# Position of the overflow-block bookkeeping within the expert pipeline of the mixture layer

A Trainium2 kernel in Tile, reviewed for correctness before it was run.

## The reference

~~~python
import jax
import jax.numpy as jnp
from jax import lax
import numpy as np
D_MODEL = 1024
BATCH = 1
SEQ = 512
DEPTH = 1
HEAD_DIM = 64
A_HEADS = 8
A_KV_HEADS = 2
B_HEADS = 8
B_KV_HEADS = 2
WINDOW = 128
BLOCK = 128
GRID_W = 64
ROPE_THETA = 10000.0
N_EXPERTS = 32
TOP_K = 4
D_FF = 1024
MOE_BLOCK = 128
SWIGLU_LIMIT = 7.0
SWIGLU_ALPHA = 1.702
LN_EPS = 1e-5
RMS_EPS = 1e-6
NEG_INF = -1e30
DN_ALPHA = (2.0 * DEPTH) ** 0.25
DN_BETA = (8.0 * DEPTH) ** -0.25
A_Q = A_HEADS * HEAD_DIM
A_KV = A_KV_HEADS * HEAD_DIM
B_Q = B_HEADS * HEAD_DIM
B_KV = B_KV_HEADS * HEAD_DIM
IN_SPLITS = (A_Q, A_KV, A_KV, B_Q, B_KV, B_KV, D_MODEL, D_MODEL)
IN_WIDTH = sum(IN_SPLITS)
IN_OFFSETS = tuple(int(o) for o in np.cumsum(IN_SPLITS)[:-1])
ALIBI_SLOPES = tuple(2.0 ** (-8.0 * (h + 1) / A_HEADS) for h in range(A_HEADS))
kernel_name = "hybrid_window_grid_attn_moe_deepnorm"
def layer_norm(x, g, b):
    xf = x.astype(jnp.float32)
    mu = jnp.mean(xf, -1, keepdims=True)
    var = jnp.mean(jnp.square(xf - mu), -1, keepdims=True)
    y = (xf - mu) * lax.rsqrt(var + LN_EPS) * g.astype(jnp.float32) + b.astype(jnp.float32)
    return y.astype(x.dtype)
def rms_norm(x, g):
    xf = x.astype(jnp.float32)
    y = xf * lax.rsqrt(jnp.mean(xf * xf, -1, keepdims=True) + RMS_EPS) * g.astype(jnp.float32)
    return y.astype(x.dtype)
def rope_1d(xs, pos):
    dim = xs.shape[-1]
    half = dim // 2
    inv = ROPE_THETA ** (-jnp.arange(half, dtype=jnp.float32) * (2.0 / dim))
    ang = pos.astype(jnp.float32)[:, None] * inv[None, :]
    cos = jnp.cos(ang)[None, :, None, :]
    sin = jnp.sin(ang)[None, :, None, :]
    x1 = xs[..., :half].astype(jnp.float32)
    x2 = xs[..., half:].astype(jnp.float32)
    return jnp.concatenate([x1 * cos - x2 * sin, x2 * cos + x1 * sin], -1)
def axial_rope(x, row, col):
    half = x.shape[-1] // 2
    y = jnp.concatenate([rope_1d(x[..., :half], row), rope_1d(x[..., half:], col)], -1)
    return y.astype(x.dtype)
def window_attention(q, k, v, sink):
    bsz, seq, n_heads, hd = q.shape
    n_kv = k.shape[2]
    grp = n_heads // n_kv
    nb = seq // BLOCK
    qb = q.reshape(bsz, nb, BLOCK, n_kv, grp, hd)
    def band(t):
        tp = jnp.pad(t, ((0, 0), (BLOCK, BLOCK), (0, 0), (0, 0)))
        tp = tp.reshape(bsz, nb + 2, BLOCK, n_kv, hd)
        return jnp.concatenate([tp[:, :-2], tp[:, 1:-1], tp[:, 2:]], axis=2)
    kb = band(k)
    vb = band(v)
    s = jnp.einsum('bnqkgd,bnskd->bnkgqs', qb, kb).astype(jnp.float32) * (hd ** -0.5)
    blk = jnp.arange(nb)[:, None] * BLOCK
    q_pos = blk + jnp.arange(BLOCK)[None, :]
    k_pos = blk - BLOCK + jnp.arange(3 * BLOCK)[None, :]
    dist_i = jnp.abs(q_pos[:, :, None] - k_pos[:, None, :])
    valid = (dist_i <= WINDOW) & (k_pos[:, None, :] >= 0) & (k_pos[:, None, :] < seq)
    dist = dist_i.astype(jnp.float32)
    slopes = jnp.asarray(ALIBI_SLOPES, jnp.float32).reshape(n_kv, grp)
    bias = jnp.where(valid[:, None, None], -slopes[None, :, :, None, None] * dist[:, None, None], NEG_INF)
    s = s + bias[None]
    sk = sink.astype(jnp.float32).reshape(1, 1, n_kv, grp, 1, 1)
    m = jnp.maximum(jnp.max(s, -1, keepdims=True), sk)
    p = jnp.exp(s - m)
    p = p / (jnp.sum(p, -1, keepdims=True) + jnp.exp(sk - m))
    o = jnp.einsum('bnkgqs,bnskd->bnqkgd', p.astype(v.dtype), vb)
    return o.reshape(bsz, seq, n_heads * hd)
def grid_attention(q, k, v):
    bsz, seq, n_heads, hd = q.shape
    n_kv = k.shape[2]
    grp = n_heads // n_kv
    nb = seq // BLOCK
    q_blocks = jnp.moveaxis(q.reshape(bsz, nb, BLOCK, n_kv, grp, hd), 1, 0)
    def one_block(qi):
        s = jnp.einsum('bqkgd,bskd->bkgqs', qi, k).astype(jnp.float32) * (hd ** -0.5)
        p = jax.nn.softmax(s, axis=-1)
        return jnp.einsum('bkgqs,bskd->bqkgd', p.astype(v.dtype), v)
    o = lax.map(one_block, q_blocks)
    return jnp.moveaxis(o, 0, 1).reshape(bsz, seq, n_heads * hd)
def token_mixer(h, w_in, a_sink, b_q_norm, b_k_norm, w_branch_a, w_branch_b, w_out):
    bsz, seq, _ = h.shape
    qa, ka, va, qg, kg, vg, ga, gb = jnp.split(h @ w_in, IN_OFFSETS, axis=-1)
    def heads(t):
        return t.reshape(bsz, seq, -1, HEAD_DIM)
    out_a = window_attention(heads(qa), heads(ka), heads(va), a_sink) @ w_branch_a
    rows = seq // GRID_W
    t = jnp.arange(rows * GRID_W)
    row = t // GRID_W
    col = t % GRID_W
    q_b = axial_rope(rms_norm(heads(qg), b_q_norm), row, col)
    k_b = axial_rope(rms_norm(heads(kg), b_k_norm), row, col)
    out_b = grid_attention(q_b, k_b, heads(vg)) @ w_branch_b
    merged = jax.nn.sigmoid(ga) * out_a + jax.nn.sigmoid(gb) * out_b
    return merged @ w_out
def routed_experts(t, w_router, b_router, w_gate, b_gate, w_up, b_up, w_down, b_down):
    n_tok, d = t.shape
    logits = (t @ w_router + b_router).astype(jnp.float32)
    top_v, top_i = lax.top_k(logits, TOP_K)
    top_w = jax.nn.softmax(top_v, axis=-1)
    n_slots = n_tok * TOP_K
    flat_e = top_i.reshape(-1)
    flat_tok = jnp.arange(n_slots) // TOP_K
    flat_w = top_w.reshape(-1)
    order = jnp.argsort(flat_e)
    e_sorted = flat_e[order]
    counts = jnp.bincount(flat_e, length=N_EXPERTS)
    padded = (counts + MOE_BLOCK - 1) // MOE_BLOCK * MOE_BLOCK
    start = jnp.cumsum(counts) - counts
    pad_end = jnp.cumsum(padded)
    pad_start = pad_end - padded
    dest = pad_start[e_sorted] + (jnp.arange(n_slots) - start[e_sorted])
    n_rows = n_slots + N_EXPERTS * MOE_BLOCK
    n_blocks = n_rows // MOE_BLOCK
    row_tok = jnp.zeros((n_rows,), jnp.int32).at[dest].set(flat_tok[order].astype(jnp.int32))
    row_w = jnp.zeros((n_rows,), jnp.float32).at[dest].set(flat_w[order])
    block_e = jnp.minimum(jnp.searchsorted(pad_end, jnp.arange(n_blocks) * MOE_BLOCK, side='right'), N_EXPERTS - 1)
    xs = t[row_tok].reshape(n_blocks, MOE_BLOCK, d)
    def expert_block(args):
        xb, e = args
        g = xb @ w_gate[e] + b_gate[e]
        u = xb @ w_up[e] + b_up[e]
        g = jnp.minimum(g, SWIGLU_LIMIT)
        u = jnp.clip(u, -SWIGLU_LIMIT, SWIGLU_LIMIT)
        act = g * jax.nn.sigmoid(SWIGLU_ALPHA * g) * (u + 1.0)
        return act @ w_down[e] + b_down[e]
    ys = lax.map(expert_block, (xs, block_e)).reshape(n_rows, d)
    out = jax.ops.segment_sum(ys.astype(jnp.float32) * row_w[:, None], row_tok, num_segments=n_tok)
    return out.astype(t.dtype)
def setup_inputs(seed: int = 0) -> dict:
    key = jax.random.key(seed)
    ks = jax.random.split(key, 24)
    def nrm(k, shape, scale):
        return jax.random.normal(k, shape, jnp.float32) * scale
    col_scale = jnp.concatenate([
        jnp.ones((A_Q + A_KV,), jnp.float32), jnp.full((A_KV,), DN_BETA, jnp.float32),
        jnp.ones((B_Q + B_KV,), jnp.float32), jnp.full((B_KV,), DN_BETA, jnp.float32),
        jnp.ones((2 * D_MODEL,), jnp.float32)])
    return {
        "x": nrm(ks[0], (BATCH, SEQ, D_MODEL), 1.0),
        "ln0_g": 1.0 + nrm(ks[1], (D_MODEL,), 0.02),
        "ln0_b": nrm(ks[2], (D_MODEL,), 0.02),
        "w_in": nrm(ks[3], (DEPTH, D_MODEL, IN_WIDTH), D_MODEL ** -0.5) * col_scale,
        "a_sink": nrm(ks[4], (DEPTH, A_HEADS), 0.5),
        "b_q_norm": 1.0 + nrm(ks[5], (DEPTH, HEAD_DIM), 0.02),
        "b_k_norm": 1.0 + nrm(ks[6], (DEPTH, HEAD_DIM), 0.02),
        "w_branch_a": nrm(ks[7], (DEPTH, A_Q, D_MODEL), A_Q ** -0.5),
        "w_branch_b": nrm(ks[8], (DEPTH, B_Q, D_MODEL), B_Q ** -0.5),
        "w_out": nrm(ks[9], (DEPTH, D_MODEL, D_MODEL), D_MODEL ** -0.5 * DN_BETA),
        "ln1_g": 1.0 + nrm(ks[10], (DEPTH, D_MODEL), 0.02),
        "ln1_b": nrm(ks[11], (DEPTH, D_MODEL), 0.02),
        "w_router": nrm(ks[12], (DEPTH, D_MODEL, N_EXPERTS), D_MODEL ** -0.5),
        "b_router": nrm(ks[13], (DEPTH, N_EXPERTS), 0.01),
        "w_gate": nrm(ks[14], (DEPTH, N_EXPERTS, D_MODEL, D_FF), D_MODEL ** -0.5),
        "b_gate": nrm(ks[15], (DEPTH, N_EXPERTS, D_FF), 0.01),
        "w_up": nrm(ks[16], (DEPTH, N_EXPERTS, D_MODEL, D_FF), D_MODEL ** -0.5 * DN_BETA),
        "b_up": nrm(ks[17], (DEPTH, N_EXPERTS, D_FF), 0.01),
        "w_down": nrm(ks[18], (DEPTH, N_EXPERTS, D_FF, D_MODEL), D_FF ** -0.5 * DN_BETA),
        "b_down": nrm(ks[19], (DEPTH, N_EXPERTS, D_MODEL), 0.01),
        "ln2_g": 1.0 + nrm(ks[20], (DEPTH, D_MODEL), 0.02),
        "ln2_b": nrm(ks[21], (DEPTH, D_MODEL), 0.02),
    }
def reference(x, ln0_g, ln0_b, w_in, a_sink, b_q_norm, b_k_norm, w_branch_a, w_branch_b, w_out,
              ln1_g, ln1_b, w_router, b_router, w_gate, b_gate, w_up, b_up, w_down, b_down,
              ln2_g, ln2_b):
    h = layer_norm(x, ln0_g, ln0_b)
    bsz, seq, d = h.shape
    for l in range(DEPTH):
        mix = token_mixer(h, w_in[l], a_sink[l], b_q_norm[l], b_k_norm[l],
                          w_branch_a[l], w_branch_b[l], w_out[l])
        h = layer_norm(DN_ALPHA * h + mix, ln1_g[l], ln1_b[l])
        ffn = routed_experts(h.reshape(bsz * seq, d), w_router[l], b_router[l], w_gate[l], b_gate[l],
                             w_up[l], b_up[l], w_down[l], b_down[l]).reshape(bsz, seq, d)
        h = layer_norm(DN_ALPHA * h + ffn, ln2_g[l], ln2_b[l])
    return h
_drawn_inputs = setup_inputs
def setup_inputs(seed=0):
    import zlib
    import numpy as np
    out = dict(_drawn_inputs(seed))
    spreads = {}
    factors = {'a_sink': 26.327,
     'b_q_norm': 8.0,
     'b_k_norm': 8.0,
     'w_branch_b': 2.699,
     'b_router': 4.655,
     'b_gate': 27.399,
     'b_up': 33.217,
     'b_down': 8.0,
     'ln2_g': 8.728,
     'ln2_b': 8.124}
    for name, (base, spread) in spreads.items():
        noise = np.random.default_rng([zlib.crc32(name.encode()), seed]).standard_normal(out[name].shape)
        drawn = base * np.exp(spread * noise) if base else spread * noise
        out[name] = jnp.asarray(drawn.astype(out[name].dtype))
    for name, factor in factors.items():
        out[name] = (out[name] * factor).astype(out[name].dtype)
    return out
~~~

## The kernel before

This version passed the check below.

Parts that the change does not touch are left out, as marked.

~~~python
import math
from contextlib import ExitStack
from itertools import chain
import concourse.bass as bass
import concourse.tile as tile
from concourse import mybir
from concourse._compat import with_exitstack
from concourse.bass import ds
F32 = mybir.dt.float32
F32R = mybir.dt.float32r
BF16 = mybir.dt.bfloat16
I32 = mybir.dt.int32
U32 = mybir.dt.uint32
AF = mybir.ActivationFunctionType
OP = mybir.AluOpType
AX = mybir.AxisListType
PSUM = bass.MemoryType.PSUM
DRAM = bass.MemoryType.DRAM
DM = 1024
T = 512
NT = T // 128
KT = DM // 128
HD = 64
NH = 8
NE = 32
ALPHA = 2.0 ** 0.25
SCALE = HD ** -0.5
SLOPES = [2.0 ** -(h + 1) for h in range(NH)]
LN_EPS = 1e-5
RMS_EPS = 1e-6
GLU_A = 1.702
GLU_MAX = GLU_A * 7.0 / (1.0 + math.exp(-GLU_A * 7.0))
BIG = 4096.0
NB = 24
C_ID, C_IE, C_KB, C_RK, C_CAP, C_P, C_PM, C_IH, C_PH, C_KC, C_END = 0, 128, 160, 192, 224, 256, 257, 259, 260, 261, 262
SMALL = {e: e in (1, 27, 30, 31) or 2 <= e <= 24 and e % 2 == 0 for e in range(NE)} | {"o": False}
CAP = [64 if SMALL[e] else 128 for e in range(NE)]
class Stream:
# ... lines 39 to 54 left out
    def load(self):
        while self.loaded < min(len(self.chunks), self.known) and self.free:
            c = self.chunks[self.loaded]
            pool, tag = c[3] = self.free.pop(0)
            raw = pool.tile([128, 2048], F32, name=tag, bufs=1)
            c[2] = raw.rearrange("p (a b) -> p a b", b=c[0][1])
            c[1](c[2])
            self.loaded += 1
    def pump(self, at):
        self.load()
        while self.split < len(self.halves) and self.split <= min(at + self.look, self.limit):
            c, view, make, last = self.halves[self.split]
            if c >= self.loaded:
# ... lines 68 to 94 left out
def hybrid_attention_moe(ctx: ExitStack, tc: tile.TileContext, x, ln0_g, ln0_b, w_in, a_sink, b_q_norm, b_k_norm,
# ... lines 96 to 102 left out
    def pool(name, **kw):
        p = tc.alloc_tile_pool(name=name, bufs=1, reuse_waits="tile", **kw)
# ... lines 105 to 111 left out
    dram = ctx.enter_context(tc.tile_pool(name="dram", bufs=1, space=DRAM))
# ... lines 113 to 119 left out
    def hl(shape):
        def make():
            return tuple(wp.tile([128, 1024], F32R, name=n, bufs=4).rearrange("p (a b) -> p a b", b=shape[1])
# ... lines 123 to 133 left out
    con = keep.tile([128, C_END], F32, name="con")
    ident = con[:, C_ID:C_ID + 128]
    acc = keep.tile([128, NT, DM], F32, name="acc")
# ... lines 137 to 139 left out
    rows = hd.tile([128, T], F32, name="kp", bufs=2)[:32, :128]
    for i, v in enumerate((ln0_g, ln0_b, ln1_g[0], ln1_b[0])):
        nc.sync.dma_start(rows[8 * i:8 * i + 8], v.rearrange("(k p) -> k p", p=128))
    sink = hd.tile([128, 2, NH], F32, name="sink")
# ... lines 144 to 204 left out
    Y = dram.tile([4 * T, DM], F32, name="Y")
# ... lines 206 to 222 left out
    def rstd_of(r, var, s, eps):
        n = list(r.shape)
        v, q = (keep.tile([128, 32], F32, name=f"nt{i}", bufs=2)[:, :math.prod(n[1:])] for i in range(2))
# ... lines 226 to 235 left out
    def row_stats(rows_, pool=keep):
        n = len(rows_)
        bs = pool.tile([128, n, 2, 6], F32, name="bst", bufs=2 if pool is keep else 1)
        mv = pool.tile([128, n, 2], F32, name="mv", bufs=2 if pool is keep else 1)
# ... lines 240 to 244 left out
    def ln_scale(mv, eps=LN_EPS, pool=keep):
        n = mv.shape[1]
        r = pool.tile([128, 2, n], F32, name="rstd", bufs=2 if pool is keep else 1)
# ... lines 248 to 250 left out
    def table(f):
        r = keep.tile([128, 1], F32, name="table", bufs=2)
# ... lines 253 to 255 left out
    hTH = h1.tile([128, KT, T], F32R, name="hTH")
    hTL = h1.tile([128, KT, T], F32R, name="hTL")
    identr = h1.tile([128, 128], F32R, name="identr")
    cols = hd.tile([128, 4, 8], F32, name="cols")
    cols1 = keep.tile([128, 2, 8], F32, name="cols1")
# ... lines 261 to 268 left out
    p = ps.tile([128, 32], F32, name="pp", bufs=2)
# ... lines 270 to 272 left out
    def h_turn(k):
        p = ps.tile([128, T], F32, name="s", bufs=3)
        for t in range(NT):
            nc.tensor.transpose(p[:, t * 128:(t + 1) * 128], acc[:, t, k * 128:(k + 1) * 128], ident)
        f = hd.tile([128, T], F32, name="P", bufs=4)
# ... lines 278 to 284 left out
    def proj_t(half, done):
        wh, wl = st.get(half)
        p = ps.tile([128, T], F32, name="pp", bufs=2)
# ... lines 288 to 293 left out
    def proj_k(halves, done, tag, bufs):
        p = [ps.tile([128, 2, 256], F32, name=tag, bufs=bufs) for _ in range(2)]
# ... lines 296 to 326 left out
    def att_scores(q, kk, pair, qb, banded, scale=None):
# ... lines 328 to 330 left out
        P, S, mx = [], [], hd.tile([128, 2], F32, name="mx", bufs=3)
        for i in range(2):
            h = 2 * pair + i
            s = ps.tile([128, T], F32, name="s", bufs=3)[:, :w]
# ... lines 335 to 337 left out
            e = hd.tile([128, T], F32, name="P", bufs=4)[:, :w]
# ... lines 339 to 346 left out
        nm = hd.tile([128, 2], F32, name="nm", bufs=3)
# ... lines 348 to 352 left out
        if banded:
            es = hd.tile([128, 2], F32, name="es", bufs=3)
            nc.vector.tensor_tensor(es, sink[:, 0, 2 * pair:2 * pair + 2], nm, op=OP.add)
        sm = hd.tile([128, 2], F32, name="sm", bufs=3)
# ... lines 357 to 369 left out
    def att_turn(banded, P, k0, k1, g):
        PT = []
        for i, e in enumerate(P):
            p = ps.tile([128, NT, 128], F32, name="pt", bufs=2)
            for b in range(k1 - k0):
                nc.tensor.transpose(p[:, b], e[:, b * 128:b * 128 + 128], ident)
            t = hd.tile([128, NT, 128], F32, name="PT", bufs=2)
# ... lines 377 to 387 left out
    def attention(q, kk, v, oT, banded, prep=None, scale=None):
        units = [(qb, pair) for qb in range(NT) for pair in range(4)]
        S, U, po = {}, {}, None
        for n in range(len(units) + 2):
# ... lines 392 to 399 left out
            if n >= 2:
                ob, pair = units[n - 2]
                if pair == 0:
                    po = ps.tile([128, 4, 128], F32, name="o")
# ... lines 404 to 408 left out
    def gates(halves, name, g):
        for c, half in enumerate(halves):
            def done(p):
                t = hd.tile([128, T], F32, name=f"{name}{c}")
# ... lines 413 to 415 left out
    kvA = h1.tile([128, 4, DM], F32R, name="kk").rearrange("p a (b c) -> p (a b) c", c=T)[:, :4]
    vA = hd.tile([128, NT, 128], F32, name="v")
    qA = h1.tile([128, NH, T], F32R, name="qs")
    oAB = [acc[:, 2 * i:2 * i + 2].rearrange("p a (b c) -> p (a b) c", c=T) for i in range(2)]
    def v_turn(vt):
        p2 = ps.tile([128, NT, 128], F32, name="s", bufs=3)
# ... lines 422 to 424 left out
    pv = [ps.tile([128, T], F32, name="pt", bufs=2) for _ in range(2)]
# ... lines 426 to 443 left out
    vt = hd.tile([128, T], F32, name="f", bufs=2)
# ... lines 445 to 452 left out
    dst = hd.tile([128, T], F32, name="tab")[:, :384]
    nc.gpsimd.dma_start(dst, dist)
    bias = [hd.tile([128, T], F32, name=f"gb{h}") for h in range(NH)]
    for h in range(NH):
        nc.vector.tensor_scalar(bias[h][:, :384], dst, -SLOPES[h] / SCALE, None, op0=OP.mult)
    zero = hd.tile([128, T], F32, name="u", bufs=1)
# ... lines 459 to 469 left out
    kvB = h1.tile([128, 4, DM], F32R, name="kk").rearrange("p a (b c) -> p (a b) c", c=T)[:, :4]
    vB = hd.tile([128, NT, 128], F32, name="v")
    qB = h1.tile([128, NH, T], F32R, name="qs")
    rk = hd.tile([128, NT, 2, HD], F32, name="gb3")
    rq = [hd.tile([128, NH, HD], F32, name=f"gb{4 + t}") for t in range(NT)]
    rs = hd.tile([128, NT, 10], F32, name="rs")
    qkn = hd.tile([128, T], F32, name="P", bufs=4)[:, :128].rearrange("p (a d) -> p a d", a=2)
    nc.gpsimd.dma_start(qkn[:, 0], b_q_norm.to_broadcast([128, HD]))
    nc.gpsimd.dma_start(qkn[:, 1], b_k_norm.to_broadcast([128, HD]))
    ropes = hd.tile([128, NT, 2, HD], F32, name="f", bufs=2)
    nc.gpsimd.dma_start(ropes, rope.rearrange("(t p) a d -> p t a d", p=128))
    tab = [hd.tile([128, NT, 2, HD], F32, name="tab"), hd.tile([128, NT, 2, HD], F32, name="f", bufs=2)]
# ... lines 482 to 492 left out
    def mean_square(dst, src):
        n, d = src.shape[1], hd.tile([128, T], F32, name="P", bufs=4)
# ... lines 495 to 497 left out
    def rotate(eng, src, scale, i, t):
        n = src.shape[1]
        u = hd.tile([128, T], F32, name="u", bufs=1)[:, :n * HD].rearrange("p (n d) -> p n d", d=HD)
# ... lines 501 to 510 left out
    def q_done(c):
        def done(t, p):
            s = slice(c * 256, c * 256 + 256)
            nc.scalar.activation(rq[t].rearrange("p n d -> p (n d)")[:, s], p, AF.Copy)
            if c == 0:
                sq[t] = hd.tile([128, T], F32, name="P", bufs=4)
# ... lines 517 to 521 left out
    def k_parts(t):
        d = parts["k", t] = hd.tile([128, 2, 2, 2, HD], F32R, name="kp", bufs=2)
# ... lines 524 to 526 left out
    def k_turn(t):
        d = parts.pop(("k", t))
        p = ps.tile([128, 4, 128], F32R, name="pt", bufs=2)
# ... lines 530 to 533 left out
    def q_parts(t):
        parts[t] = []
        for i in range(2):
            d = hd.tile([128, 4, 2, HD], F32R, name="kp", bufs=2)
# ... lines 538 to 541 left out
    def q_turn(t):
        for i, d in enumerate(parts.pop(t)):
            p = ps.tile([128, 4, 128], F32R, name="pt", bufs=2)
# ... lines 545 to 597 left out
    for i, n in enumerate(("qs", "kk")):
        d = h1.tile([128, 4, DM], F32R, name=n).rearrange("p a (b c) -> p (a b) c", c=T)
# ... lines 600 to 605 left out
    M = []
    for cc in range(4):
        for i, g in enumerate((gA, gB)):
            wh, wl = st.get(h_br[2 * cc + i])
            for c in (2 * cc, 2 * cc + 1):
                nc.scalar.activation(g[c], g[c], AF.Sigmoid)
                p = ps.tile([128, T], F32, name="s", bufs=3)
# ... lines 613 to 616 left out
        for c in (2 * cc, 2 * cc + 1):
            m = hd.tile([128, T], F32, name="f", bufs=2)
            nc.vector.tensor_tensor(m, gA[c], gB[c], op=OP.add)
            h, l = hd.tile([128, T], F32R, name=f"ga{c}"), hd.tile([128, T], F32R, name=f"gb{c}")
# ... lines 621 to 623 left out
    for n, v in (("g1", ln1_g), ("b1", ln1_b)):
        for i in range(2):
            gv[n, i] = hd.tile([128, T], F32, name="P", bufs=4)
            nc.gpsimd.dma_start(gv[n, i], v[:, i * 512:i * 512 + 512].to_broadcast([128, 512]))
    wr = hd.tile([128, 2, KT, NE], F32, name="tab")
    nc.gpsimd.dma_start(wr[:, 0], w_router[0].rearrange("(k p) e -> p k e", p=128))
    nc.vector.tensor_tensor(wr[:, 1], wr[:, 0], cols[:, 2][:, :, None].to_broadcast([128, KT, NE]), op=OP.mult)
    cb = hd.tile([128, NE], F32, name="cb")
    nc.gpsimd.dma_start(cb, b_router.to_broadcast([128, NE]))
    p = ps.tile([128, NE], F32, name="o")
# ... lines 634 to 637 left out
    h1d = dram.tile([T, DM], F32, name="h1d")
# ... lines 639 to 650 left out
    def norm(t, o):
        (r, nmr), = ln_stats([o], LN_EPS / ALPHA ** 2)
        z[t] = [hd.tile([128, T], F32, name=("ga", "gb")[i] + str(t)) for i in range(2)]
# ... lines 654 to 656 left out
    def z_turn(t):
        zt[t] = []
        for i in range(2):
            p = ps.tile([128, 4, 128], F32, name="pp", bufs=2)
            for j in range(4):
                nc.tensor.transpose(p[:, j], z[t][i][:, j * 128:j * 128 + 128], ident)
            zt[t].append(hd.tile([128, 4, 128], F32, name="kp", bufs=2))
            nc.scalar.activation(zt[t][i], p, AF.Copy)
    def route(t):
        p = ps.tile([128, NE], F32, name="pp", bufs=2)
# ... lines 667 to 682 left out
    def places(t):
        p = ps.tile([128, NE], F32, name="pt", bufs=2)
# ... lines 685 to 692 left out
    oo = [[ps.tile([128, T], F32, name=n, bufs=b) for _ in range(2)] for n, b in (("pp", 2), ("pt", 2), ("s", 3))]
    oo.append([ps.tile([128, T], F32, name=n, bufs=b) for n, b in (("s", 3), ("o", 1))])
# ... lines 695 to 699 left out
    lh = rp.tile([128, 2, NT, NE], F32, name="lh")
    lg, hot = lh[:, 0], lh[:, 1]
    m8 = rp.tile([128, NT, 8], F32, name="m8")
    hotb = rp.tile([128, NT, NE], BF16, name="hotb")
    od = hd.tile([128, 2, 128], F32, name="PT", bufs=2)
    nc.gpsimd.dma_start(od, order)
    to = rp.tile([128, 2, 128], BF16, name="to")
    tri, ones = to[:, 0], to[:, 1]
    cnt64 = tri
    cnt1 = rp.tile([128, 128], BF16, name="cnt1")
# ... lines 710 to 712 left out
    posp = rp.tile([128, NT, NE], F32, name="posp")
    def hots_of(places, eng=nc.vector, n=0, pool=rp, small=False):
        d = pool.tile([128, NT, 128], BF16, name=f"hots{n % 2}")
# ... lines 716 to 719 left out
    hot0 = hd.tile([128, NT, 128], F32, name="PT", bufs=2)
    bgu = rp.tile([128, 2, T], F32R, name="bgu")
    es = rp.tile([128, 2, NE], F32R, name="es")
# ... lines 723 to 728 left out
    for i in range(4):
        raws.append(hd.tile([128, T], F32, name=("u", "v", "f", "f")[i], bufs=(1, 1, 2, 2)[i])[:32])
# ... lines 731 to 743 left out
    aux = rp.tile([128, NT, NE, 6], BF16, name="aux")
# ... lines 745 to 766 left out
    zp = [ps.tile([128, 4, 128], F32, name="s", bufs=3) for _ in range(2)]
# ... lines 768 to 777 left out
    cnt = keep.tile([128, NE], F32, name="cnt")
    small = hd.tile([128, T], F32, name="u", bufs=1)
    key, kcol, cmp_, rk1 = small[:32, 0:32], small[:32, 32:33], small[:32, 64:96], small[:32, 96:97]
    atT = rp.tile([32, NE], F32, name="atT")
# ... lines 782 to 785 left out
    p = ps.tile([128, NE + 1], F32, name="pt", bufs=2)
# ... lines 787 to 797 left out
    pn = ps.tile([128, NE], F32, name="pp", bufs=2)
# ... lines 799 to 803 left out
    def turned(*names):
        return [mp.tile([128, 8, 128], F32R, name=n) for n in names]
    tokI = ax.tile([128, NE], I32, name="tokI")
    dstI = ax.tile([128, NE], I32, name="dstI")
    wgt = ax.tile([128, NE], F32, name="wgt")
    turnI = ax.tile([1, NE], I32, name="turnI")
    turns = ax.tile([128, NE], F32, name="turns")
# ... lines 811 to 814 left out
    XT = {0: turned("xth", "xtl")}
    for k in range(KT):
        f = mp.tile([128, T], F32, name="rT")[:, k % 4 * 128:k % 4 * 128 + 128]
# ... lines 818 to 839 left out
    def choose(e0, n):
        c = 6
        p = ps.tile([128, 2, 8], F32, name="t", bufs=2)
        for i in range(n):
            select(p[:, i, :c], 1, hots[e0 + i], aux[:, :, e0 + i], 0, c)
        q = mp.tile([128, 2, 8], F32, name="picked", bufs=2)[:, :n, :c]
# ... lines 846 to 852 left out
    xg = mp.tile([128, DM], F32, name="xg0")
# ... lines 854 to 859 left out
    def turn(h, l, src, i):
        p = ps.tile([128, 4, 128], F32, name="t", bufs=2)
# ... lines 862 to 866 left out
    ew = keep.tile([128, NT, 2], F32, name="ew")
    R, RP = lh[:, 1], lh[:, 0]
    def by_expert(src, name):
        d = mp.tile([32, T], F32, name=name).rearrange("p (t c) -> p t c", t=NT)
        p = ps.tile([32, NT, 128], F32, name="t", bufs=2)
# ... lines 872 to 875 left out
    def by_turn(dst, src):
        p = ps.tile([128, NT, NE], F32, name="t", bufs=2)
# ... lines 878 to 897 left out
        by_turn(RP, rb["r"])
    def parts_by_turn():
        tmp = mp.tile([128, 3, NT, NE], F32, name="y")
        tmp, a, b = tmp[:, 0], tmp[:, 1], tmp[:, 2]
        nc.vector.tensor_copy(a, hotb)
        for d in (1, 2, 4, 8, 16):
            nc.vector.tensor_copy(b[:, :, :d], a[:, :, :d])
            nc.vector.tensor_tensor(b[:, :, d:], a[:, :, d:], a[:, :, :NE - d], op=OP.add)
            a, b = b, a
        nc.vector.tensor_tensor(aux[:, :, :, 5], a, hotb, op=OP.subtract)
        nc.vector.tensor_copy(aux[:, :, :, 2], RP)
        nc.vector.tensor_tensor(tmp, RP, aux[:, :, :, 2], op=OP.subtract)
        nc.vector.tensor_copy(aux[:, :, :, 3], tmp)
        nc.vector.tensor_tensor(aux[:, :, :, 4], tmp, aux[:, :, :, 3], op=OP.subtract)
        count(ps.tile([128, NE], F32, name="t", bufs=2))
    AT, G, U = {}, {}, {}
    def products64(halves, xt, sel, q, name, at):
        o = ps.tile([128, T], F32, name=f"{name}0")
        for j, half in enumerate(halves):
            for f in at.get(j, ()):
                f()
            w = st.get(half)
            if j == 0 and sel is not None:
                nc.tensor.matmul(o, sel, bgu[:, q], start=True, stop=False, skip_group_check=True)
            for i in range(2):
                nc.tensor.matmul(o[64 * i:64 * i + 64], xt(j), w[:, 0, i * 512:i * 512 + 512],
                                 start=j == 0 and sel is None, stop=j == 7, skip_group_check=True)
            st.done(half)
        return o
    def products(halves, xt, sel, q, name, at, get=None):
        o = [ps.tile([128, T], F32, name=f"{name}{i}") for i in range(2)]
        for j, half in enumerate(halves):
            for f in at.get(j, ()):
                f()
            wh, wl = (get or st.get)(half)
            for i in range(2):
                s = slice(i * 512, i * 512 + 512)
                if j == 0 and sel is not None:
                    nc.tensor.matmul(o[i], sel[i], bgu[:, q], start=True, stop=False)
                mm3(o[i], xt[0][:, j], xt[1][:, j], wh[:, 0, s], wl[:, 0, s], j == 0 and sel is None, j == 7)
        return o
    def silu(e):
        if SMALL[e]:
            G[e] = mp.tile([128, T], F32, name="sg")
            nc.scalar.activation(G[e], PG[e], AF.Silu, scale=GLU_A)
            return
        G[e] = mp.tile([128, DM], F32, name="sg")
        for i in range(2):
            nc.scalar.activation(G[e][:, i * 512:i * 512 + 512], PG[e][i], AF.Silu, scale=GLU_A)
    def act(e, i):
        s = slice(i * 512, i * 512 + 512)
        u = PU[e] if SMALL[e] else PU[e][i]
        nc.vector.tensor_scalar(u, u, -6.0, 8.0, op0=OP.max, op1=OP.min)
        nc.vector.scalar_tensor_tensor(G[e][:, s], G[e][:, s], GLU_MAX, u, op0=OP.min, op1=OP.mult)
    def result(o, w, to, dest):
        y = mp.tile([128, DM], F32, name="y")
        for i in range(2):
            nc.scalar.activation(y[:, i * 512:i * 512 + 512], o[i], AF.Copy, scale=w)
        nc.gpsimd.indirect_dma_start(out=to[:], out_offset=bass.IndirectOffsetOnAxis(ap=dest, axis=0), in_=y,
                                     in_offset=None, bounds_check=4 * T - 1, oob_is_err=False)
    def result64(o, w, dest):
        y = mp.tile([128, T], F32, name="y")
        nc.scalar.activation(y, o, AF.Copy, scale=w)
        nc.gpsimd.indirect_dma_start(out=Y[:].rearrange("r (h d) -> (r h) d", h=2),
                                     out_offset=bass.IndirectOffsetOnAxis(ap=dest, axis=0), in_=y,
                                     in_offset=None, bounds_check=8 * T - 1, oob_is_err=False)
    PG, PU, PD = {}, {}, {}
    def sel_of(e):
        if SMALL[e]:
            return sel64[e]
        return [es[:, q, e:e + 1].to_broadcast([128, 128]) for q in range(2)]
    sel64 = {}
    def turned64(d, src):
        p = ps.tile([128, 4, 128], F32, name="t", bufs=2)
        for b in range(4):
            nc.tensor.transpose(p[:, b], src[:, b:T:4], ident)
        nc.scalar.activation(d, p, AF.Copy)
        return lambda j: d[:, j % 4, j // 4 * 64:j // 4 * 64 + 64]
    def x_turn(e, i):
        if e < NE:
            if SMALL[e]:
                if i:
                    return
                sel64[e] = mp.tile([128, 128], F32R, name="bd" if e == 1 else "xtl")
                nc.scalar.activation(sel64[e].rearrange("p (a b) -> p a b", a=2),
                                     es[:, :, e:e + 1].to_broadcast([128, 2, 64]), AF.Copy)
                XT[e] = turned64(mp.tile([128, 4, 128], F32, name="y" if e == 1 else "xth"), xg)
                i = 1
            else:
                if i == 0:
                    XT[e] = turned("xth", "xtl")
                turn(*XT[e], xg, i)
            if i == 1 and e + 1 < NE:
                gather(xg, tokI[:, e + 1:e + 2], SMALL[e + 1])
    def a_turn(e, i):
        if SMALL[e]:
            if i == 0:
                AT[e] = turned64(mp.tile([128, 4, 128], F32, name="xth" if e == NE - 1 else "ath"), G[e])
            return
        if i == 0:
            AT[e] = turned("ath", "atl")
        turn(*AT[e], G[e], i)
    def r_turn():
        rb["b"] = mp.tile([32, DM], F32, name="bd")
        nc.gpsimd.dma_start(rb["b"], b_down[0])
    def base(t, i):
        p = ps.tile([128, T], F32, name="t", bufs=2)
        s = slice(i * 512, i * 512 + 512)
        nc.tensor.matmul(p, rb["r"][:, t], rb["b"][:, s], start=True, stop=True)
        nc.vector.scalar_tensor_tensor(acc[:, t, s], acc[:, t, s], ALPHA, p, op0=OP.mult, op1=OP.add)
    def add_rank(r, t, src):
        nc.gpsimd.dma_start(acc[:, t], src[r * T + t * 128:r * T + t * 128 + 128], accum_op=OP.add)
    def add_chunk(r, q):
        v = st.get(h_rank[r, q])
        for t in (2 * q, 2 * q + 1):
            nc.vector.tensor_tensor(acc[:, t], acc[:, t], v[:, t % 2], op=OP.add)
        st.done(h_rank[r, q])
    lastT, lastY, lastP = {}, {}, {}
    def last_turn(e):
        if not lastT:
            d = mp.tile([128, 2, NT, 128], F32, name="bd")
            lastT.update({i: d[:, i] for i in range(2)})
        p = ps.tile([128, NT, 128], F32, name="t", bufs=2)
        for t in range(NT):
            nc.tensor.transpose(p[:, t], posp[:, t, e:e + 1].to_broadcast([128, 128]), ident)
        nc.vector.tensor_scalar(lastT[e % 2], p, con[:, C_PH:C_PH + 1], None, op0=OP.is_equal)
    def last_result(e):
        lastY[e] = mp.tile([128, T], F32, name="y" if e % 2 else "sg")
        nc.scalar.activation(lastY[e], PD[e], AF.Copy, scale=wgt[:, e:e + 1])
    def last_acc(t, part=range(2)):
        for i in part:
            n, b = ((("u0", 1), ("u1", 1)), (("d1", 1), ("g1", 1)), (("t", 2), ("t", 2)), (("g0", 1), ("d0", 1)))[t][i]
            lastP[t, i] = ps.tile([128, T], F32, name=n, bufs=b)
            nc.tensor.matmul(lastP[t, i], ident, two(acc[:, t])[i], start=True, stop=False, skip_group_check=True)
    def last_add(e, t, part=range(2)):
        for i in part:
            s = slice(64 * i, 64 * i + 64)
            nc.tensor.matmul(lastP[t, i], lastT[e % 2][s, t], lastY[e][s], start=False, stop=e == NE - 1,
                             skip_group_check=True)
    eb = ax.tile([128, 3, NB + 1], F32, name="eb")
    ct = ax.tile([1, 1 + NB], I32, name="ct")
    def blocks():
        nov = mp.tile([128, T], F32, name="rT")[:, :4 * NE].rearrange("p (a b) -> p a b", a=4)
        x = nov[:, 3]
        nc.vector.tensor_tensor(x, cnt, con[:, C_CAP:C_CAP + NE], op=OP.subtract)
        nc.vector.tensor_scalar(nov[:, 0], x, 0.0, None, op0=OP.is_gt)
        for c in (128.0, 256.0, 384.0):
            nc.vector.scalar_tensor_tensor(nov[:, 0], x, c, nov[:, 0], op0=OP.is_gt, op1=OP.add)
        a, b = nov[:, 1], nov[:, 2]
        nc.vector.tensor_copy(a, nov[:, 0])
        for d in (1, 2, 4, 8, 16):
            nc.vector.tensor_copy(b[:, :d], a[:, :d])
            nc.vector.tensor_tensor(b[:, d:], a[:, d:], a[:, :NE - d], op=OP.add)
            a, b = b, a
        nc.vector.tensor_tensor(b, a, nov[:, 0], op=OP.subtract)
        nc.vector.scalar_tensor_tensor(b, b, 128.0, con[:, C_CAP:C_CAP + NE], op0=OP.mult, op1=OP.subtract)
        blk = mp.tile([128, DM], F32, name="bd")[:, :NB * NE].rearrange("p (a b) -> p a b", b=NE)
        of = mp.tile([128, DM], F32, name="y")[:, :NB * NE].rearrange("p (a b) -> p a b", b=NE)
        bc = [128, NB, NE]
        num = iota_e[:, :NB, None]
        nc.vector.tensor_tensor(blk, a[:, None].to_broadcast(bc), num.to_broadcast(bc), op=OP.is_le)
        nc.vector.reduce_sum(eb[:, 0, :NB, None], blk, AX.X)
        nc.vector.tensor_tensor(blk, eb[:, 0, :NB, None].to_broadcast(bc), iota_e[:, None].to_broadcast(bc),
                                op=OP.is_equal)
        nc.vector.tensor_tensor(of, blk, b[:, None].to_broadcast(bc), op=OP.mult)
        nc.vector.reduce_sum(eb[:, 1, :NB, None], of, AX.X)
        nc.vector.scalar_tensor_tensor(eb[:, 1, :NB], iota_e[:, :NB], 128.0, eb[:, 1, :NB], op0=OP.mult,
                                       op1=OP.subtract)
        nc.vector.tensor_tensor(of, blk, turns[:, None].to_broadcast(bc), op=OP.mult)
        nc.vector.reduce_sum(eb[:, 2, :NB, None], of, AX.X)
        nc.vector.tensor_copy(ct[:, 0:1], a[:1, NE - 1:NE])
        nc.vector.tensor_copy(ct[:, 1:], eb[:1, 2, :NB])
    def kind(e):
        return products64 if SMALL[e] else products
    def gates_of(e, at):
        PG[e] = kind(e)(HG[e], XT[e], sel_of(e), 0, "g", at)
    def ups_of(e, at):
        at[0] = [lambda: silu(e)]
        PU[e] = kind(e)(HU[e], XT[e], sel_of(e), 1, "u", at)
        act(e, 0)
        if not SMALL[e]:
            act(e, 1)
    def first_rows():
        choose(0, 2)
        gather(xg, tokI[:, 1:2], SMALL[1])
        start(2, 1)
    gates_of(0, {1: [places_of_experts], 2: [places_by_turn, weights_of_experts, lambda: start(0, 2)],
                 3: [weights_by_turn], 4: [parts_by_turn], 6: [first_rows]})
    ups_of(0, {1: [lambda: choose(2, 1)], 2: [lambda: start(3, 2)], 4: [lambda: choose(3, 2)], 6: [lambda: x_turn(1, 0)]})
    for e in range(NE):
        f = e + 1
        if f < NE:
            gates_of(f, {5: [lambda: a_turn(e, 0)], 6: [lambda: a_turn(e, 1)]})
            at = {}
            n = min(2, NE - 3 - f)
            if f % 2 == 0 and n > 0:
                at[2] = [lambda: start(f + 3, n)]
                at[4] = [lambda: choose(f + 3, n)]
            if f == 3:
                at[1] = [r_turn]
            if 4 <= f < 8:
                at[3] = [lambda: base(f - 4, 0)]
                at[5] = [lambda: base(f - 4, 1)]
            if f == 10:
                at[6] = [blocks]
            ups_of(f, at)
            at = {5: [lambda: x_turn(e + 2, 0)], 6: [lambda: x_turn(e + 2, 1)]}
            if e == NE - 3:
                at[2] = [lambda: last_turn(f)]
            if e == NE - 2:
                at = {2: [lambda: a_turn(f, 0)], 4: [lambda: last_turn(f)]}
        else:
            at = {6: [lambda: table(AF.Sqrt)]}
        PD[e] = kind(e)(HD_[e], AT[e], None, None, "d", at)
        if e >= NE - 2:
            last_result(e)
        elif SMALL[e]:
            result64(PD[e], wgt[:, e:e + 1], dstI[:, e:e + 1])
        else:
            result(PD[e], wgt[:, e:e + 1], Y, dstI[:, e:e + 1])
        if e == NE - 3:
            st.known = 1 << 30
            st.load()
        if e == NE - 2:
            gb = st.get(h_g2)
            for q in range(2):
                for r in range(4):
                    add_chunk(r, q)
                for t in (2 * q, 2 * q + 1):
                    part = range(2 if t < 3 else 1)
                    last_acc(t, part)
                    last_add(e, t, part)
    def slot(dtype):
        p, tag = st.free.pop(0)
        return p.tile([128, 2, DM], dtype, name=tag, bufs=1)
    st.free = [f for f in st.free if f[0] is not mp]
    res = [f[:, i] for f in (slot(F32), slot(F32)) for i in range(2)]
    def ln2_norm(ts, of):
        for t, (r, nmr) in zip(ts, ln_scale(row_stats([of(t) for t in ts]))):
            for a, z in zip(of(t), two(res[t])):
                nc.scalar.activation(z, a, AF.Identity, bias=nmr, scale=r)
    def ln2_affine(t):
        for i in range(2):
            nc.vector.tensor_tensor(two(res[t])[i], two(res[t])[i], two(gb[:, 0])[i], op=OP.mult)
            eng = nc.vector if 2 * t + i > 4 else nc.gpsimd
            eng.tensor_tensor(two(res[t])[i], two(res[t])[i], two(gb[:, 1])[i], op=OP.add)
        nc.sync.dma_start(out[t * 128:t * 128 + 128], res[t])
    for t in range(NT):
        if t == 3:
            last_acc(t, [1])
            last_add(NE - 2, t, [1])
        last_add(NE - 1, t)
    for t in (0, 2):
        ln2_norm((t, t + 1), lambda t: [lastP[t, i] for i in range(2)])
    for t in range(NT):
        ln2_affine(t)
    n_over = nc.values_load(ct[:1, 0:1], min_val=0, max_val=NB)
    with tc.If(n_over > 0):
        for t in range(NT):
            for i in range(2):
                nc.vector.tensor_copy(two(acc[:, t])[i], lastP[t, i])
    close(ps, mp)
    with tc.If(n_over > 0):
        mp, ps = pool("lp"), pool("lps", space=PSUM)
        Y2 = dram.tile([4 * T, DM], F32, name="Y2")
        zero = mp.tile([128, DM], F32, name="y")
        nc.vector.memset(zero, 0.0)
        for i in range(16):
            nc.gpsimd.dma_start(Y2[i * 128:i * 128 + 128], zero)
        xg = mp.tile([128, DM], F32, name="xg0")
        nc.gpsimd.memset(xg, 0.0)
        with tc.For_i(0, n_over, 1) as i:
            eng = [mybir.EngineType.SP]
            e = nc.values_load(ct[:1, ds(i + 1, 1)], engines=eng, min_val=0, max_val=NE - 1)
            col = mp.tile([128, 3], F32, name="col")
            for j in range(3):
                nc.vector.tensor_copy(col[:, j:j + 1], eb[:, j, ds(i, 1)])
            oh = mp.tile([128, NE], F32, name="oh")
            nc.vector.tensor_scalar(oh, iota_e, col[:, 0:1], None, op0=OP.is_equal)
            pe = mp.tile([128, NT, NE], F32, name="pe")
            nc.vector.tensor_tensor(pe, posp, oh[:, None].to_broadcast([128, NT, NE]), op=OP.mult)
            pl = mp.tile([128, NT], F32, name="pl")
            nc.vector.reduce_sum(pl[:, :, None], pe, AX.X)
            nc.vector.tensor_scalar(pl, pl, col[:, 1:2], None, op0=OP.subtract)
            ae = mp.tile([128, NT, 6, NE], F32, name="ae")
            nc.vector.tensor_tensor(ae, aux.rearrange("p t e c -> p t c e"),
                                    oh[:, None, None].to_broadcast([128, NT, 6, NE]), op=OP.mult)
            a8 = mp.tile([128, NT, 6], F32, name="a8")
            nc.vector.reduce_sum(a8[:, :, :, None], ae, AX.X)
            ab = mp.tile([128, NT, 6], BF16, name="ab")
            nc.vector.tensor_copy(ab, a8)
            p = ps.tile([128, 1, 6], F32, name="t", bufs=2)
            select(p[:, 0], 1, hots_of(pl, pool=mp), ab, 0, 6)
            q = mp.tile([128, 1, 6], F32, name="picked")
            nc.vector.tensor_copy(q, p)
            ti, di = (mp.tile([128, 1], I32, name=f"i{j}") for j in range(2))
            w1 = mp.tile([128, 1], F32, name="w1")
            tokens_of(ti, q)
            weights_of(w1, di, q, ti)
            gather(xg, ti)
            sel = mp.tile([128, 2], F32R, name="sel")
            nc.vector.tensor_tensor(sel, con[:, C_PM:C_PM + 2], col[:, 2:3].to_broadcast([128, 2]), op=OP.is_equal)
            def fetch(w):
                def get(j):
                    raw = mp.tile([128, DM], F32, name="raw", bufs=3)
                    nc.sync.dma_start(raw, w[0, ds(e, 1)].rearrange("a (p j) f -> (a p) j f", j=8)[:, j])
                    h, l = hl((1, DM))()
                    split_to(h[:, 0], l[:, 0], raw)
                    return h, l
                return get
            xt = XT["o"] = turned("xth", "xtl")
            for j in range(2):
                turn(*xt, xg, j)
            sb = [sel[:, q:q + 1].to_broadcast([128, 128]) for q in range(2)]
            PG["o"] = products(range(8), xt, sb, 0, "g", {}, fetch(w_gate))
            PU["o"] = products(range(8), xt, sb, 1, "u", {}, fetch(w_up))
            silu("o")
            act("o", 0)
            act("o", 1)
            for j in range(2):
                a_turn("o", j)
            o = products(range(8), AT["o"], None, None, "d", {}, fetch(w_down))
            result(o, w1, Y2, di)
        for r in range(4):
            for t in range(NT):
                add_rank(r, t, Y2)
        for t in range(NT):
            ln2_norm((t,), lambda t: two(acc[:, t]))
            ln2_affine(t)
        close(ps, mp)
_INS = ["x", "ln0_g", "ln0_b", "w_in", "a_sink", "b_q_norm", "b_k_norm", "w_branch_a", "w_branch_b", "w_out", "ln1_g",
        "ln1_b", "w_router", "b_router", "w_gate", "b_gate", "w_up", "b_up", "w_down", "b_down", "ln2_g", "ln2_b"]
def _tables():
    import numpy as np
    c = np.zeros((128, C_END), np.float32)
    i = np.arange(128)
    c[:, C_ID:C_ID + 128] = np.eye(128)
    d = np.abs(i[:, None] + 128 - np.arange(384)[None])
    dist = np.where(d <= 128, d, 1e32).astype(np.float32)
    order = np.stack([i[:, None] < i[None], np.broadcast_to(i + 1, (128, 128))], 1).astype(np.float32)
    c[:, C_IE:C_IE + NE] = np.arange(NE)
    c[:, C_P] = i
    for q in range(2):
        c[:, C_PM + q] = np.where(i // 64 == q, i % NE, -1)
    c[:, C_IH] = i // 64
    c[:, C_CAP:C_CAP + NE] = CAP
    c[:, C_PH] = i % 64 + 1
    c[:, C_KB:C_KB + NE] = np.arange(NE) + np.where(np.arange(NE) < 1, 1e5, 0.0)
    c[:NE, C_KC] = c[0, C_KB:C_KB + NE]
    turns = [e for e in range(1, NE) if SMALL[e]] + [e for e in range(1, NE) if not SMALL[e]] + [0]
    c[:, C_RK + np.array(turns)] = np.arange(NE)
    inv = np.float32(10000.0) ** (-np.arange(16, dtype=np.float32) * np.float32(2.0 / 32))
    t = np.arange(T)
    rope = np.zeros((T, 2, HD), np.float32)
    for h, pos in enumerate((t // 64, t % 64)):
        ang = pos.astype(np.float32)[:, None] * inv[None]
        for j, sgn in ((0, -1.0), (1, 1.0)):
            rope[:, 0, 32 * h + 16 * j:32 * h + 16 * j + 16] = np.cos(ang)
            rope[:, 1, 32 * h + 16 * j:32 * h + 16 * j + 16] = sgn * np.sin(ang)
    return {"consts": c, "dist": dist, "order": order, "rope": rope}
def kernel(**inputs):
    import numpy as np
    import concourse.bacc as bacc
    from concourse.bass_utils import run_bass_kernel_spmd
    nc = bacc.Bacc("TRN2", target_bir_lowering=False, num_devices=1)
    arrays, args = {}, []
    for name, a in [*((n, inputs[n]) for n in _INS), *_tables().items()]:
        a = np.ascontiguousarray(a)
        arrays[f"in_{name}_dram"] = a
        args.append(nc.dram_tensor(f"in_{name}_dram", a.shape, mybir.dt.from_np(a.dtype), kind="ExternalInput").ap())
    args.append(nc.dram_tensor("out_0_dram", (1, T, DM), F32, kind="ExternalOutput").ap())
    with tile.TileContext(nc) as tc:
        hybrid_attention_moe(tc, *args)
    return run_bass_kernel_spmd(nc, [arrays], core_ids=[0]).results[0]["out_0_dram"]
~~~

## The change

`blocks` works out from the per-expert counts which experts exceed their capacity, how many extra 128-row blocks are needed, and the expert, offset and turn of each block. It leaves these in `eb` and `ct` for the loop at the end of the kernel. The change runs this VectorE bookkeeping during the up-projection of expert 2 instead of expert 10. The counts are already known by then, so the overflow tables are ready early and the later expert steps carry less VectorE work.

~~~diff
--- before.py
+++ after.py
@@ -1097,10 +1097,10 @@
                 at[1] = [r_turn]
             if 4 <= f < 8:
                 at[3] = [lambda: base(f - 4, 0)]
                 at[5] = [lambda: base(f - 4, 1)]
-            if f == 10:
-                at[6] = [blocks]
+            if f == 2:
+                at[1] = [blocks]
             ups_of(f, at)
             at = {5: [lambda: x_turn(e + 2, 0)], 6: [lambda: x_turn(e + 2, 1)]}
             if e == NE - 3:
                 at[2] = [lambda: last_turn(f)]
~~~

## The check

The check is the build for the chip, then a run in the instruction-level simulator with its race detector on. The run must end, and the outputs must be finite and agree with the reference within bounds. The ways it can end:

A. it passes
B. a data race: two accesses to the same memory (SBUF, PSUM or DRAM) that nothing orders, a PSUM bank conflict among them
C. a semaphore race: a wait that different increments can meet, or an increment or clear that is not ordered with a wait and can change what the wait sees
D. deadlock or hang: instructions wait on each other for ever, whether the build finds the cycle, the simulator stops, or the run times out
E. NaN or inf turns up in an output or on the way
F. wrong values: finite, but they differ from the reference by more than the check allows
G. a read of memory that was never written or still holds another tile's data, or an access out of bounds
H. the build refuses the kernel: no space, an operand or instruction that the hardware rules do not allow, or a check of the builder such as low-precision accumulation
I. the chip stops the program with an error

## The review, before the run

**What moves.** Only the trace position of `blocks` changes, from `f == 10`, `at[6]` to `f == 2`, `at[1]`. The arithmetic is the same. The risk lies in its inputs and in its three borrowed single-buffer scratch tags of `mp`: `rT`, `bd` and `y`.

**Inputs, safe.** `cnt`, `turns`, `iota_e` and `con` are prepared before `gates_of(0, ...)`, or at the latest by `parts_by_turn` in `gates_of(0)`. `eb` and `ct` are allocated before the expert loop and, outside `blocks`, first read after it. `posp` and `aux` are not written by `blocks`.

**Hook table, safe.** At `f == 2` the dictionary gets `at[2]` (`start`) and `at[4]` (`choose`), and `ups_of` sets `at[0]`. `at[1]` is free, since `r_turn` takes `at[1]` only at `f == 3`.

**PSUM and semaphores, safe.** `blocks` touches no PSUM, and Tile derives all waits.

**Tag `y`.** The earlier users are `parts_by_turn`, `XT[1]` (read by the products of expert 1) and `result(PD[0], ...)`. All are traced before `ups_of(2)`, so `of` can follow them. The next user is `result64(PD[1], ...)`, which must wait for `of`.

**Tag `bd`.** `sel64[1]` is last read at j == 0 of `ups_of(1)`, so it is finished. The next user is now `rb["b"] = mp.tile([32, DM], F32, name="bd")` in `r_turn` at `f == 3`. Before the change `rb["b"]` came ahead of `blk`. Now `blk` comes ahead of `rb["b"]`.

**Tag `rT`, the place of least trust.** `nov` takes `mp.tile([128, T], F32, name="rT")`. The early `rT` tiles in the `XT[0]` build are dead by now. The question is where `rb["r"]` lives.

It is made by `by_expert(src, name)` as `mp.tile([32, T], F32, name=name)`, and the call sits in lines left out. It is written during `gates_of(0)` and read by `by_turn(RP, rb["r"])`. It is then read by `base(t, i)`, `nc.tensor.matmul(p, rb["r"][:, t], rb["b"][:, s], ...)`, at f = 4, 5, 6 and 7, two calls each.

Its slot must therefore stay untouched from expert 0 to f = 7. Among the visible `mp` tags, `xth`, `xtl`, `ath`, `atl`, `sg`, `y`, `bd`, `xg0` and `picked` are all rewritten in that span. `rT` is the only visible one that is not. It also matches in bytes per partition and in name, since `R` turned is `rT`. The old position, f == 10, was after the last `base`.

**If `rb["r"]` is in `rT`, the waits close a circle:**
1. `nov`'s first write needs the single `rT` slot. That slot is released only after the eighth `base` matmul, at f = 7.
2. `blk` is computed from `a`, a part of `nov`, so its first write into `bd` waits for `nov`.
3. `rb["b"]` is the next `bd` tile in code order, so the `b_down` DMA waits for `blk` to be written and released.
4. Every `base` matmul reads `rb["b"]`, so `rb["r"]` is never released.

A second circle runs through `y`. `of` waits for `blk`, `result64` of expert 1 waits for `of`, and the single-buffer PSUM accumulator `d0` is then never drained for expert 2. No order satisfies these edges. The build would report a slot deadlock rather than let `nov` overwrite `rb["r"]`, so silent wrong values are unlikely.

**If `rb["r"]` has a tag of its own,** nothing else blocks. `nov`, `blk` and `of` run on VectorE, release their slots, and the kernel passes as before.

**Numerics.** The values are integer-valued floats and do not change with position.

Chances: A 13%, B 1%, C 1%, D 80%, E 0.5%, F 1.5%, G 2%, H 1%, I 0%.

Forecast: D.

## The result

The version deadlocked.

~~~text
DeadlockException: Deadlock detected!
Tile rT_4504 (needed by I-4505, InstTensorTensor from kernel.py::1042) is waiting for a slot of tag 'rT' (without tag= or offset=, a tile's tag is its name) of pool 'mp' (bufs=1); all of that tag's slots are held by rT_3989.
Tile t_4629 (needed by I-4630, InstMatmult from kernel.py::863) is waiting for a slot of tag 't' (without tag= or offset=, a tile's tag is its name) of pool 'pm' (bufs=2); all of that tag's slots are held by t_4555, t_4604.
Tile raw0_1_4643 (needed by I-4644, InstDMACopy from kernel.py::192) is waiting for a slot of tag 'raw0_1' (without tag= or offset=, a tile's tag is its name) of pool 'wp' (bufs=1); all of that tag's slots are held by raw0_1_4389.
If the tiles on a line above must be live at the same time, raise bufs= for their tag or give some of them another tag.
  line 1269, in kernel: with tile.TileContext(nc) as tc:
~~~

## The repair

A later version passed the same check. Against the failing version:

~~~diff
--- before.py
+++ after.py
@@ -1081,31 +1081,29 @@
         choose(0, 2)
         gather(xg, tokI[:, 1:2], SMALL[1])
         start(2, 1)
     gates_of(0, {1: [places_of_experts], 2: [places_by_turn, weights_of_experts, lambda: start(0, 2)],
                  3: [weights_by_turn], 4: [parts_by_turn], 6: [first_rows]})
     ups_of(0, {1: [lambda: choose(2, 1)], 2: [lambda: start(3, 2)], 4: [lambda: choose(3, 2)], 6: [lambda: x_turn(1, 0)]})
     for e in range(NE):
         f = e + 1
         if f < NE:
-            gates_of(f, {5: [lambda: a_turn(e, 0)], 6: [lambda: a_turn(e, 1)]})
+            gates_of(f, {1: [blocks] if f == 10 else [], 5: [lambda: a_turn(e, 0)], 6: [lambda: a_turn(e, 1)]})
             at = {}
             n = min(2, NE - 3 - f)
             if f % 2 == 0 and n > 0:
                 at[2] = [lambda: start(f + 3, n)]
                 at[4] = [lambda: choose(f + 3, n)]
             if f == 3:
                 at[1] = [r_turn]
             if 4 <= f < 8:
                 at[3] = [lambda: base(f - 4, 0)]
                 at[5] = [lambda: base(f - 4, 1)]
-            if f == 2:
-                at[1] = [blocks]
             ups_of(f, at)
             at = {5: [lambda: x_turn(e + 2, 0)], 6: [lambda: x_turn(e + 2, 1)]}
             if e == NE - 3:
                 at[2] = [lambda: last_turn(f)]
             if e == NE - 2:
                 at = {2: [lambda: a_turn(f, 0)], 4: [lambda: last_turn(f)]}
         else:
             at = {6: [lambda: table(AF.Sqrt)]}
         PD[e] = kind(e)(HD_[e], AT[e], None, None, "d", at)
~~~

## Which parts matter

Each of these was run through the same check:

- only the part of the repair at lines 1090 to 1090 (from `gates_of(f, {5: [lambda: a_turn(e, 0)], 6: [lambda: a_turn(e, 1)]})`) of the failing version: deadlocked, as before
- only the part of the repair at lines 1101 to 1102 (from `if f == 2:`) of the failing version: was refused by the build ("  line 1267, in kernel: with tile.TileContext(nc) as tc:")

## Why

The fault is the call `if f == 2:` / `at[1] = [blocks]`. It puts the first write of `nov = mp.tile([128, T], F32, name="rT")` between an older `rT` tile and the readers that keep that tile alive.

**What the message names.** Line 1042 is `nc.vector.tensor_tensor(x, cnt, con[:, C_CAP:C_CAP + NE], op=OP.subtract)`, where `x` is part of `nov`. It is the first instruction of `blocks`. It waits for the one `rT` slot, held by rT_3989.

**Who the holder is.** The `rT` tiles used in building `XT[0]` have no visible reader left. The tile that fits is `rb["r"]`, made by `by_expert` during `gates_of(0)`. Its tag is passed in a line left out, so this is inferred.

**Code order.**
1. `rb["r"]` is written, during expert 0.
2. `nov`, `blk` (tag `bd`) and `of` (tag `y`) are written by `blocks`, in `ups_of(2)`.
3. `rb["b"] = mp.tile([32, DM], F32, name="bd")` is written by `r_turn`, in `ups_of(3)`.
4. `base` reads `rb["r"]` and `rb["b"]` in `ups_of(4)` to `ups_of(7)`, twice each.

**The circle.** `nov` needs the slot of `rb["r"]`, which is free only after the eighth `base` matmul. Each `base` matmul needs `rb["b"]`. Tiles of tag `bd` are first written in code order, so `rb["b"]` comes after `blk`. `blk` is computed from `a`, which is a part of `nov`. No order of the instructions satisfies this.

**The other two lines of the message.** Line 863 lies inside `turn`, which transposes into a PSUM tile of tag `t`. Both slots are held by tiles with numbers above 4504. The first `t` users visible after `blocks` are, in order, `choose(5, 2)`, `x_turn(3, 0)`, `x_turn(3, 1)`, `a_turn(2, 0)`, `x_turn(4, 0)`, `a_turn(3, 0)`, `a_turn(3, 1)` and `base(0, 0)`. If numbers follow code order and no left-out line uses `t`, the waiter is `x_turn(3, 1)`, `a_turn(3, 0)` or `a_turn(3, 1)`. If every instruction also takes a number, more of them lie between `nov` and `a_turn(3, 0)` than the 125 from 4504 to 4629, which leaves `x_turn(3, 1)`. The waits for `t` and for the weight buffer `raw0_1` look like followers of the first, since no line of `blocks` touches those tags.

**The repair.** It has two parts.
- Deleting the call at `f == 2` takes `nov` out of the live span of the holder.
- `1: [blocks] if f == 10 else []` in `gates_of` calls `blocks` again, three trips after the last `base`. There `rb["b"]` precedes `blk`, so the waits of `blocks` for `rT` and `bd` point to readers in earlier code.

The runs of the parts agree. With only the new call the early call remains, and the build deadlocked as before. With only the deletion `blocks` is never called, and the build refused the kernel. A fitting reason is that `eb` and `ct` are read at the end but then written nowhere; the printed line names only the `TileContext` statement, so this is not confirmed. Both parts are needed, one against the deadlock and one to fill the tables.

This cures the ordering and does not silence the check. Moving from `at[6]` of `ups_of(10)`, as in the version that passed, to hook 1 of `gates_of(10)` does not matter for the fault: both places come after the last `base`.

**Not settled.** The message shows no line for `bd` or `y`, so it does not show which link the scheduler met first. Giving `nov` a tag of its own would remove the first wait if SBUF has room (not run).

## On a chip

Nothing reaches a chip, because the tool message comes from the build when the `TileContext` closes. The circle is not a mere objection of the checker: the tile waits cannot all be met, and the Trainium skill, "Debugging Trainium Hangs", lists an unsatisfiable set of dependencies or semaphore waits as a cause of kernel hangs.

## The review in hindsight

The review forecast D and named the right tag. The deciding step was to ask who still owned `rT` at `f == 2`. By elimination over the visible `mp` tags it placed `rb["r"]` there, then followed `base` to `rb["b"]`, and `bd` back to `blk`. It marked the left-out name as the open point. The message confirms the waiter, the tag and an older `rT` holder.

Two steps are weaker. "A second circle runs through `y`" stops at `d0` not being drained for expert 2, and does not say how that keeps `rb["r"]` alive.

"PSUM and semaphores, safe" is true of what `blocks` itself touches, but the `t` slots were caught in the deadlock, and the review did not list the users of `t` after the new position.

## What to carry to other kernels

When a block of work is moved earlier, list every single-buffer tag it borrows, and for each find the current holder and that holder's last reader in code order. If a last reader now comes after the borrower, check whether that reader needs anything the borrower makes or holds up, including a later tile of another borrowed tag. A borrowed tag whose old holder is still live, together with a second tag whose tiles change their order, can close a circle, even though the arithmetic is unchanged.
